# A change to a kernel

A Trainium2 kernel in Tile. Each change is traced through the code before it is run; then its result is given, and at the end why.

## The inputs

From the reference program:

~~~python
D_MODEL = 1024
BATCH = 1
SEQ = 512
DEPTH = 2
N_MEM = 256
GRID_W = 64
EPS = 1e-6
FOURIER_GROUPS = 4
FOURIER_GROUP_DIM = D_MODEL // 8
FOURIER_WIDTH = FOURIER_GROUPS * FOURIER_GROUP_DIM
NA_HEADS = 4
NA_HEAD_DIM = D_MODEL // 8
NA_WIDTH = NA_HEADS * NA_HEAD_DIM
NA_KH = 8
NA_KW = 16
AB_IN_WIDTH = FOURIER_WIDTH + 3 * NA_WIDTH
AB_OUT_WIDTH = FOURIER_WIDTH + NA_WIDTH
CONV_WIDTH = 3
XA_HEADS = 4
XA_HEAD_DIM = D_MODEL // XA_HEADS
D_FF = 2 * D_MODEL
N_EVEN = (DEPTH + 1) // 2
N_ODD = DEPTH // 2
DEPTH_2 = 1
RET_HEADS = 8
RET_DK = 64
RET_DV = 128
DN_HEADS = 8
DN_DK = 128
DN_DV = 128
CHUNK = 128
SHORT_CONV = 4
FFN_CONV = 3
D_FF_2 = 2816
ROPE_BASE = 10000.0
GN_EPS = 1e-5
RET_QK = RET_HEADS * RET_DK
RET_V = RET_HEADS * RET_DV
DN_QK = DN_HEADS * DN_DK
DN_V = DN_HEADS * DN_DV
SPLITS = (RET_QK, RET_QK, RET_V, RET_V, DN_QK, DN_QK, DN_V, DN_V, DN_HEADS, DN_HEADS, D_MODEL, D_MODEL)
D_IN = sum(SPLITS)
DN_CONV_CH = 2 * DN_QK + DN_V
def setup_inputs(seed=0):
    out = dict(first_inputs(seed))
    for name, value in second_inputs(seed + 1).items():
        if name != "x":
            out[name + "_2"] = value
    return out
def setup_inputs(seed=0):
    import zlib
    import numpy as np
    out = dict(_drawn_inputs(seed))
    spreads = {}
    factors = {'rpb': 8.0,
     'ffn_conv_b': 2.687,
     'ret_norm_g_2': 3.455,
     'dn_norm_g_2': 3.848,
     'ffn_conv_b_2': 8.0}
    for name, (base, spread) in spreads.items():
        noise = np.random.default_rng([zlib.crc32(name.encode()), seed]).standard_normal(out[name].shape)
        drawn = base * np.exp(spread * noise) if base else spread * noise
        out[name] = __import__('jax').numpy.asarray(drawn.astype(out[name].dtype))
    for name, factor in factors.items():
        out[name] = (out[name] * factor).astype(out[name].dtype)
    return out
~~~

## The kernel

This version passes the check below. Parts that the changes do not touch are left out, as marked.

~~~python
import math
from contextlib import ExitStack
import numpy as np
import concourse.bass as bass
import concourse.tile as tile
from concourse import mybir
F32 = mybir.dt.float32
F32R = mybir.dt.float32r
I32 = mybir.dt.int32
AF = mybir.ActivationFunctionType
ALU = mybir.AluOpType
AX = mybir.AxisListType
PSUM = bass.MemoryType.PSUM
PE = mybir.EngineType.PE
ACT = mybir.EngineType.Activation
DVE = mybir.EngineType.DVE
P = 128
T = 512
D = 1024
KD = D // P
AHEAD = 50
BOOST = 100
NEG = -1.0e30
SLOTS = 74
RETFILL = 103000
RLAG = 3
LAG = 2
XLAG = 1
EPS = 1e-6
GN_EPS = 1e-5
NEAR = [(0, 1), (0, 2), (1, 3), (2, 3)]
BIAS = [(0, 0), (1, 0), (2, 0), (0, 256)]
VECS = [
# ... lines 34 to 38 left out
VSIZE = {
# ... lines 40 to 44 left out
VOFF = {}
_o = 0
for _n, _ in VECS:
# ... lines 48 to 50 left out
NV = _o + 20
def host_layout(inp):
    f = {k: np.asarray(v) for k, v in inp.items()}
    A = {}
    def colb(W):
        K, N = W.shape
        return np.ascontiguousarray(W.reshape(K // P, P, N // P, P).transpose(2, 1, 0, 3).reshape(N // P, P, K))
    def rowb(W, kk):
        K, N = W.shape
        return np.ascontiguousarray(W.reshape(K // (P * kk), kk, P, N).transpose(0, 2, 1, 3).reshape(-1, P, kk * N))
# ... lines 61 to 64 left out
    for n, _ in VECS:
# ... lines 66 to 103 left out
    I = np.arange(P)
# ... lines 105 to 137 left out
    A["rope"] = np.ascontiguousarray(np.concatenate(
        [np.tile(np.cos(ang), (4, 1)), np.tile(np.sin(ang), (4, 1))], 1).astype(np.float32))
# ... lines 140 to 143 left out
class Net:
    def __init__(self, tc, A, ctx):
        self.tc, self.nc, self.A = tc, tc.nc, A
        nc = self.nc
        pool = lambda name, bufs, **k: ctx.enter_context(tc.tile_pool(name=name, bufs=bufs, **k))
# ... lines 149 to 157 left out
        self.pend = []
        self.clock = 0.0
        self.keys, self.values = ([], []), ([], [])
        self.born = {}
# ... lines 162 to 167 left out
    def u(self, s):
        self.n += 1
        return f"{s}_{self.n}"
    def v(self, name, i=0):
        o = VOFF[name] + i
        return self.vec[:, o:o + 1]
    def const(self, shape, name, dt=F32):
        return self.cp.tile(list(shape), dt, tag=name, name=name)
    def slot(self, shape=(P, T), name="u", dt=F32):
        return self.up.tile(list(shape), dt, tag="u", name=self.u(name))
    def mini(self, shape, tag, bufs=2):
        return self.mp.tile(list(shape), F32, tag=tag, name=self.u(tag), bufs=bufs)
    def bank(self, shape=(P, T), name="o"):
        return self.po.tile(list(shape), F32, tag="o", name=self.u(name))
    def gbank(self, name="g"):
        return self.pg.tile([P, T], F32, tag="g", name=self.u(name))
    def weight(self, src, n, parts=1):
        nc = self.nc
        with self.tc.high_priority(offset=AHEAD):
            raw = self.wp.tile([P, 1024], F32, tag="raw", name=self.u("raw"))
            hi = self.wp.tile([P, 1024], F32R, tag="hi", name=self.u("whi"))
            lo = self.wp.tile([P, 1024], F32R, tag="lo", name=self.u("wlo"))
            for i in range(parts):
                s = slice(i * n // parts, (i + 1) * n // parts)
                nc.sync.dma_start(raw[:, s], src[:, s])
                self.split(raw[:, s], hi[:, s], lo[:, s])
        return hi, lo
    def split(self, v, hi, lo):
        self.nc.scalar.activation(out=hi, in_=v, func=AF.Copy)
        self.nc.vector.tensor_tensor(out=lo, in0=v, in1=hi.bitcast(F32), op=ALU.subtract)
    def parts(self, v, shape=(P, T), name="s"):
        hi, lo = self.slot(shape, name, F32R), self.slot(shape, name, F32R)
        self.split(v, hi, lo)
        return hi, lo
    def scaled(self, ps, r):
        z = self.slot(name="z")
        self.nc.vector.tensor_tensor(out=z, in0=ps, in1=r, op=ALU.mult)
        return z
    def mm3(self, ps, a, b, start, stop):
        mm = self.nc.tensor.matmul
        mm(ps, a[0], b[0], start=start, stop=False)
        mm(ps, a[0], b[1], start=False, stop=False)
        mm(ps, a[1], b[0], start=False, stop=stop)
    def gemm(self, W, mt, xs, n=T, order=None):
        K = len(xs)
        order = order or range(K)
        ps = self.gbank()
        for c0 in range(0, K, 8):
            m = min(8, K - c0)
            hi, lo = self.weight(self.A[W][mt][:, c0 * P:(c0 + m) * P], m * P)
            for i in range(m):
                k = order[c0 + i]
                sl = slice((k - c0) * P, (k - c0 + 1) * P)
                self.mm3(ps[:, :n], (hi[:, sl], lo[:, sl]), xs[k], c0 + i == 0, c0 + i == K - 1)
                if i % 4 == 3:
                    self.flush()
                    yield 2600 * n // T
        return ps
    def begin(self, W, xs, order, cuts, count):
        out = []
        for mt in range(count):
# ... lines 229 to 238 left out
        return out
    def begun(self, b, xs, order, i):
        ps, hi, lo = b
        k = order[i]
        sl = slice(k * P, (k + 1) * P)
        self.mm3(ps, (hi[:, sl], lo[:, sl]), xs[k], i == 0, i == len(order) - 1)
    def resume(self, W, m, xs, order=None, begun=(), cut=0):
        if m >= len(begun):
            return (yield from self.gemm(W, m, xs))
        for i in range(cut, len(order)):
            self.begun(begun[m], xs, order, i)
        yield 650 * (len(order) - cut)
        return begun[m][0]
    @staticmethod
    def run(g):
        for _ in g:
            pass
# ... lines 256 to 279 left out
    def mix(*gs):
        gs = list(gs)
        while gs:
            for g in list(gs):
                c = next(g, None)
                if c is None:
                    gs.remove(g)
                else:
                    yield c
    def ripe(self, *keys, lag=5000):
        while any(k not in self.born or self.clock - self.born[k] < lag for k in keys):
            yield 2600
    def x_tile(self, h, g):
        nc = self.nc
        hi, lo = self.slot(name="xh", dt=F32R), self.slot(name="xl", dt=F32R)
        nc.scalar.activation(out=hi, in_=h, func=AF.Copy, scale=g)
        nc.vector.scalar_tensor_tensor(out=lo, in0=h, scalar=g, in1=hi.bitcast(F32), op0=ALU.mult, op1=ALU.subtract)
        return hi, lo
    def sq_acc(self, acc, h, scale=1.0):
        nc = self.nc
        n = h.shape[-1]
        sq = self.slot((P, n), "sq")
        nc.scalar.activation(out=sq, in_=h, func=AF.Square, scale=scale)
        if acc is None:
            return sq
        nc.vector.tensor_tensor(out=acc, in0=acc, in1=sq, op=ALU.add)
        return acc
    def rsqrt(self, x, out, y, w):
        nc = self.nc
        nc.scalar.activation(out=y, in_=x, func=AF.Ln)
        nc.scalar.activation(out=y, in_=y, func=AF.Exp, scale=-0.5)
        nc.scalar.activation(out=w, in_=y, func=AF.Square)
        nc.vector.scalar_tensor_tensor(out=w, in0=x, scalar=-0.5, in1=w, op0=ALU.mult, op1=ALU.mult)
        nc.vector.scalar_tensor_tensor(out=out, in0=w, scalar=1.5, in1=y, op0=ALU.add, op1=ALU.mult)
    def power(self, x, out):
        h = self.half[:, :, None] if len(x.shape) == 3 else self.half
        self.nc.gpsimd.tensor_tensor(out=out, in0=x, in1=h.to_broadcast(list(x.shape)), op=ALU.pow)
    def rstd(self, acc, n=T, div=D, eps=EPS):
        nc = self.nc
        ps = self.bank(name="ss")
        nc.tensor.matmul(ps[:, :n], self.ones, acc, start=True, stop=True)
        x, y, w = [self.slot((P, n), s) for s in "xyw"]
        nc.vector.tensor_scalar(out=x, in0=ps[:, :n], scalar1=1.0 / div, scalar2=eps, op0=ALU.mult, op1=ALU.add)
        out = self.slot((P, n), "r")
        self.rsqrt(x, out, y, w)
        return out
    def flush(self):
        now = [f for n, f in self.pend if n <= 1]
        self.pend = [(n - 1, f) for n, f in self.pend if n > 1]
        for f in now:
            f()
    def set_pend(self, acc, after=2):
        def f():
            self.r = self.rstd(acc)
        self.pend.append((after, f))
    def tok(self, row):
        nc = self.nc
        ps = self.bank((P, 4, P), "tk")
        for i in range(4):
            nc.tensor.transpose(ps[:, i, :], row[:, i * P:(i + 1) * P], self.ident)
        t = self.mini((P, 4), "tok")
        nc.vector.tensor_copy(t, ps[:, :, 0])
        return t
    @staticmethod
    def rows(ap):
        return ap.rearrange("p (c r) -> p r c", r=8)
    @staticmethod
    def cut(ap):
        return ap.rearrange("p (r c) -> p r c", r=8)
    def residual(self, W, xs, gname, gi, begun=(), order=None, cut=0, reorder=False):
        nc = self.nc
        x, acc = [], None
# ... lines 352 to 365 left out
    def by_tokens(self, W, xs, nt, kk, nn, out):
        ps = [[self.gbank("v") for _ in range(nn)] for _ in range(nt)]
        K = len(xs)
# ... lines 369 to 386 left out
        def squares():
            a = None
            for m in ms:
                a = self.sq_acc(a, m)
            acc.append(a)
        def rest():
            r = self.rstd(acc[0], 256)
            def tile(k):
                nc.vector.scalar_tensor_tensor(out=ms[k], in0=ms[k], scalar=self.v("mem_norm_g", k), in1=r, op0=ALU.mult, op1=ALU.mult)
                t = self.slot((P, 2, 256), "mm", F32R)
                self.split(ms[k], t[:, 0, :], t[:, 1, :])
                out.append((t[:, 0, :], t[:, 1, :]))
            for k in range(KD):
                self.pend.append((2 + k, lambda k=k: tile(k)))
# ... lines 401 to 403 left out
    def softmax(self, s, p, scale):
        nc = self.nc
        a = s.shape[1]
        mx, nm, sm, rs = [self.mini((P, a), f"{t}{a}", 4) for t in ("mx", "nm", "sm", "rs")]
        nc.vector.tensor_reduce(out=mx, in_=s, op=ALU.max, axis=AX.X)
        nc.vector.tensor_scalar(out=nm, in0=mx, scalar1=-scale, scalar2=None, op0=ALU.mult)
        for i in range(a):
            nc.scalar.activation(out=p[:, i, :], in_=s[:, i, :], func=AF.Exp, scale=scale, bias=nm[:, i:i + 1], accum_out=sm[:, i:i + 1])
        nc.vector.reciprocal(rs, sm)
        for i in range(a):
            nc.scalar.activation(out=p[:, i, :], in_=p[:, i, :], func=AF.Copy, scale=rs[:, i:i + 1])
    def start(self, qk):
# ... lines 416 to 421 left out
        raw = [self.wp.tile([P, 1024], F32, tag="raw", name=self.u("raw")) for _ in range(2)]
        hi = [self.wp.tile([P, 1024], F32R, tag="hi", name=self.u("whi")) for _ in range(2)]
        lo = [self.wp.tile([P, 1024], F32R, tag="lo", name=self.u("wlo")) for _ in range(2)]
        def load(i, s):
            nc.sync.dma_start(raw[i][:, s], A["w_qk"][4 * i][:, s])
        parts = [slice(0, 256), slice(256, 512), slice(512, 1024)]
# ... lines 428 to 453 left out
        qk[0] = [self.parts(z) for z in [self.scaled(p, self.r) for p in ps]]
# ... lines 455 to 457 left out
        zf, vs, qk, mids = [], [], {}, []
        order = [4, 5, 6, 7, 0, 1, 2, 3]
        def project(hd):
            out = []
            for i in (hd, 4 + hd):
                ps = yield from self.gemm("w_qk", i, self.x)
                out.append(self.scaled(ps, self.r))
            qk[hd] = [self.parts(z) for z in out]
            self.born["na", hd] = self.clock
        def values():
            rt = self.tok(self.r)
            pv = []
            yield from self.by_tokens("w_v", self.x, 4, 2, 1, pv)
            for t in range(4):
                hi, lo = self.slot(name="vh", dt=F32R), self.slot(name="vl", dt=F32R)
                s = rt[:, t:t + 1]
                with self.tc.high_priority(offset=AHEAD):
                    nc.scalar.activation(out=hi, in_=pv[t][0], func=AF.Copy, scale=s)
                    nc.vector.scalar_tensor_tensor(out=lo, in0=pv[t][0], scalar=s, in1=hi.bitcast(F32), op0=ALU.mult, op1=ALU.subtract)
                vs.append((hi, lo))
        def folded(g):
            ps = yield from self.gemm("w_zf", g, self.x)
            z = self.scaled(ps, self.r)
            e = self.slot((P, 2, 256), "eo")
            for i, op in ((0, ALU.add), (1, ALU.subtract)):
                nc.vector.tensor_tensor(out=e[:, i, 1:4], in0=z[:, 1:4], in1=z[:, 7:4:-1], op=op)
                nc.vector.tensor_tensor(out=e[:, i, 4:], in0=z[:, 8:260], in1=z[:, 511:259:-1], op=op)
            nc.vector.tensor_copy(e[:, 0, 0:1], z[:, 0:1])
            nc.vector.memset(e[:, 1, 0:1], 0.0)
            nc.vector.tensor_copy(mids[0][:, g, 0:1], z[:, 4:5])
            zf.append(e)
# ... lines 489 to 529 left out
        def enter(hd):
            bias = []
            for o, n in ((0, 512), (512, 384), (896, 384)):
                bias.append(self.slot((P, n), "bias"))
                nc.sync.dma_start(bias[-1], A["rpbias"][hd][:, o:o + n])
            heads[hd] = (bias, [], [], {})
        def score(hd, t):
            if t == 1 and hd < 3:
                enter(hd + 1)
            bias, _, _, ps = heads[hd]
            q, k = qk[hd]
            a, b = NEAR[t]
            n = P * (b - a + 1)
            s = self.bank((P, n), "s")
            sl = slice(t * P, (t + 1) * P)
            kk = slice(a * P, (b + 1) * P)
            self.mm3(s, (q[0][:, sl], q[1][:, sl]), (k[0][:, kk], k[1][:, kk]), True, True)
            p = self.slot((P, 1, n), "p")
            i, o = BIAS[t]
            nc.vector.scalar_tensor_tensor(out=p[:, 0, :], in0=s, scalar=P ** -0.5, in1=bias[i][:, o:o + n], op0=ALU.mult, op1=ALU.add)
            self.softmax(p, p, 1.0)
            ps[t] = p[:, 0, :]
        def turn(hd, t):
            _, pth, ptl, ps = heads[hd]
            for x in (pth, ptl):
                while t == 0 and len(x) < 4:
                    x.append(self.slot(name="pt", dt=F32R))
            a, b = NEAR[t]
            pt = self.bank((P, b - a + 1, P), "pt")
            sl = slice(t * P, (t + 1) * P)
            for i in range(b - a + 1):
                nc.tensor.transpose(pt[:, i, :], ps[t][:, i * P:(i + 1) * P], self.ident)
            for i in range(b - a + 1):
                self.split(pt[:, i, :], pth[a + i][:, sl], ptl[a + i][:, sl])
        def apply(hd):
            _, pth, ptl, _ = heads[hd]
            o = self.bank()
            b = slice(hd * P, (hd + 1) * P)
            for kt, q0, q1 in ((0, 0, 2), (3, 2, 4), (1, 0, 3), (2, 1, 4)):
                r = slice(q0 * P, q1 * P)
                self.mm3(o[:, r], (vs[kt][0][:, b], vs[kt][1][:, b]), (pth[kt][:, r], ptl[kt][:, r]), kt == 0, kt == 2)
            ys[4 + hd] = self.parts(o)
# ... lines 572 to 587 left out
        with self.tc.high_priority(offset=5 * AHEAD):
# ... lines 589 to 592 left out
        for _ in range(2):
            next(f)
        self.run(s)
        for _ in range(2):
# ... lines 597 to 600 left out
    def memory_keys(self, l):
        assert len(self.mem) == KD
        for m in range(KD):
            ps = yield from self.gemm(f"xa_wk{l}", m, self.mem, 256)
            t = self.slot((P, 2, 256), "k", F32R)
            self.split(ps[:, :256], t[:, 0, :], t[:, 1, :])
            self.keys[l].append((t[:, 0, :], t[:, 1, :]))
    def memory_values(self, l):
        pv = []
        yield from self.by_tokens(f"xa_wv{l}", self.mem, 2, 1, 2, pv)
        for i in range(4):
            self.values[l].append(self.parts(pv[i // 2][i % 2]))
# ... lines 613 to 615 left out
        ks, vs = self.keys[l], self.values[l]
        def query(hd):
            q = []
            for e in range(2):
                ps = yield from self.gemm(f"xa_wq{l}", 2 * hd + e, self.x)
                q.append(self.parts(self.scaled(ps, self.r)))
            qs[hd] = q
        heads = {}
        def score(hd, t2):
            if t2 == 0:
                heads[hd] = ([self.slot(name="pth", dt=F32R) for _ in range(2)], [self.slot(name="ptl", dt=F32R) for _ in range(2)], {})
            s = self.bank((P, 2, 256), "s")
            q = qs[hd]
            for tt in range(2):
                sl = slice((2 * t2 + tt) * P, (2 * t2 + tt + 1) * P)
                for e in range(2):
                    self.mm3(s[:, tt, :], (q[e][0][:, sl], q[e][1][:, sl]), ks[2 * hd + e], e == 0, e == 1)
            p = self.slot((P, 2, 256), "p")
            self.softmax(s, p, 1.0 / 16.0)
            heads[hd][2][t2] = p
        def turn(hd, t2):
            pth, ptl, ps = heads[hd]
            pt = self.bank((P, 2, 2, P), "pt")
            for tt in range(2):
                for i in range(2):
                    nc.tensor.transpose(pt[:, i, tt, :], ps[t2][:, tt, i * P:(i + 1) * P], self.ident)
            s2 = slice(2 * t2 * P, (2 * t2 + 2) * P)
            for i in range(2):
                self.split(pt[:, i].rearrange("p a b -> p (a b)"), pth[i][:, s2], ptl[i][:, s2])
        def apply(hd):
            pth, ptl, _ = heads[hd]
            for e in range(2):
                o = self.bank()
                n, b = divmod(2 * hd + e, 4)
                b = slice(b * P, (b + 1) * P)
                for i in range(2):
                    v = vs[2 * i + n]
                    self.mm3(o, (v[0][:, b], v[1][:, b]), (pth[i], ptl[i]), i == 0, i == 1)
                ys[2 * hd + e] = self.parts(o)
# ... lines 655 to 672 left out
        def fill():
            yield from query(1)
            yield from self.memory_values(l)
            yield from query(2)
            yield from query(3)
            begun.extend((yield from self.begin(f"xa_wo{l}", ys, order, (4, 6), 2)))
# ... lines 679 to 683 left out
    def taps(self, z, n, w, i, step, b=None):
        nc = self.nc
        g = self.slot(name="cv")
        c = n - 1
        if b is None:
            nc.scalar.activation(out=g, in_=z[:, c:T + c], func=AF.Copy, scale=self.v(w, i + c * step))
        else:
            nc.scalar.activation(out=g, in_=z[:, c:T + c], func=AF.Identity, scale=self.v(w, i + c * step), bias=b)
        for k in range(n - 1):
            nc.vector.scalar_tensor_tensor(out=g, in0=z[:, k:T + k], scalar=self.v(w, i + k * step), in1=g, op0=ALU.mult, op1=ALU.add)
        return g
    def padded(self, left, right):
        nc = self.nc
        z = self.zp.tile([P, T + left + right], F32, tag="zp", name=self.u("zp"))
        if left:
            nc.gpsimd.memset(z[:, 0:left], 0.0)
        if right:
            nc.gpsimd.memset(z[:, T + left:], 0.0)
        return z
# ... lines 703 to 741 left out
    def block1(self, stop=None):
# ... lines 743 to 755 left out
        self.ffn(1)
    def residual_between(self, W, xs):
        nc = self.nc
        gg = self.const((P, KD), "gg")
# ... lines 760 to 770 left out
        def f():
            p1, p2 = self.bank(name="ss"), self.bank(name="ss")
            nc.tensor.matmul(p1, self.ones, acc, start=True, stop=True)
            nc.tensor.matmul(p2, self.ones, accg, start=True, stop=True)
            x1, x, y, w = [self.slot(name=s) for s in ("x1", "x", "y", "w")]
            nc.vector.tensor_scalar(out=x1, in0=p1, scalar1=1.0 / D, scalar2=EPS, op0=ALU.mult, op1=ALU.add)
            nc.vector.tensor_scalar(out=y, in0=x1, scalar1=EPS, scalar2=None, op0=ALU.mult)
            nc.vector.scalar_tensor_tensor(out=x, in0=p2, scalar=1.0 / D, in1=y, op0=ALU.mult, op1=ALU.add)
            self.r = self.slot(name="r")
            self.rsqrt(x, self.r, y, w)
            def first():
                self.rf = self.slot(name="rf")
                y, w = self.slot(name="y"), self.slot(name="w")
                self.rsqrt(x1, self.rf, y, w)
            self.pend.append((7, first))
        self.pend.append((2, f))
    def delta_scalars(self):
        nc, A = self.nc, self.A
        S = lambda n: self.const((P, 4, 8), n)
# ... lines 790 to 831 left out
        pr = self.bank((P, 4, P), "pr")
# ... lines 833 to 846 left out
        self.aside = self.dp.tile([KD, P, T], F32, tag="aside", name="aside")
# ... lines 848 to 850 left out
    def delta(self, ys):
# ... lines 852 to 855 left out
        sl = lambda c: slice(c * P, (c + 1) * P)
        S = lambda n: self.const((P, 8, 4), n)
# ... lines 858 to 861 left out
        out1 = [self.dp.tile([P, T], F32, tag=f"out{g}", name=f"out{g}") for g in range(2)]
        out2 = self.dp.tile([P, 32, 32], F32, tag="back", name="back")
        def channel(mt, name, h, to):
            ps = yield from self.gemm("w_dqkv", mt, self.x)
            z = self.padded(3, 0)
            nc.vector.tensor_tensor(out=z[:, 3:], in0=ps, in1=self.r, op=ALU.mult)
            g = self.taps(z, 4, "dn_conv_w_2", mt, 24)
            nc.scalar.activation(out=g, in_=g, func=AF.Silu)
            to[h] = g
            self.born[name, h] = self.clock
        def scalars():
            self.born["ba"] = yield from self.gemm("w_ba", 0, self.x)
        def key(h):
            yield from channel(8 + h, "k", h, ks)
        def query_value(h):
            yield from channel(h, "q", h, qs)
            yield from channel(16 + h, "v", h, vts)
        def gate(h):
            ps = yield from self.gemm("w_dz", h, self.x)
            z = self.scaled(ps, self.r)
            nc.scalar.activation(out=z, in_=z, func=AF.Silu)
            dzs[h] = z
            self.born["dz", h] = self.clock
        def early():
            yield from self.delta_scalars()
            def decay(h):
                ps = self.bank((P, 4, P), "lt")
                pf = ps.rearrange("p a b -> p (a b)")
                r = self.identr[:, h:h + 1].to_broadcast([P, P])
                nc.tensor.matmul(pf, r, self.grh, start=True, stop=False)
                nc.tensor.matmul(pf, r, self.grl, start=False, stop=False)
                nc.tensor.matmul(ps, self.identr, self.maskr[:, None, :].to_broadcast([P, 4, P]), start=False, stop=True)
                lt[h] = full("lt")
                for c in C4:
                    nc.scalar.activation(out=lt[h][:, c, :], in_=ps[:, c, :], func=AF.Exp, bias=self.ng[:, c, h:h + 1])
            def product(h):
                ps = self.bank((P, 4, P), "kk")
                for c in C4:
                    nc.tensor.matmul(ps[:, c, :], ks[h][:, sl(c)], ks[h][:, sl(c)], start=True, stop=True)
                cn[h] = full("cn")
                nc.vector.tensor_tensor(out=cn[h], in0=ps, in1=lt[h], op=ALU.mult)
                dg = full("dg")
                nc.vector.tensor_tensor(out=dg, in0=ps, in1=self.ident[:, None, :].to_broadcast([P, 4, P]), op=ALU.mult)
                nc.vector.tensor_reduce(out=ss[:, h, :], in_=dg, op=ALU.add, axis=AX.X)
            def lengths(b):
                x = self.mini((P, 2, 4), "sx")
                nc.vector.tensor_scalar(out=x, in0=ss[:, b], scalar1=EPS, scalar2=None, op0=ALU.add)
                self.power(x, rk[:, b])
                nc.vector.tensor_tensor(out=rinv[:, b], in0=x, in1=rk[:, b], op=ALU.mult)
                nc.vector.tensor_tensor(out=x, in0=rk[:, b], in1=rk[:, b], op=ALU.mult)
                nc.vector.scalar_tensor_tensor(out=ns[:, b], in0=x, scalar=-1.0, in1=self.beta[:, :, b].rearrange("p c h -> p h c"), op0=ALU.mult, op1=ALU.mult)
            def compact(h):
                g = h // 4
                if h % 4 == 0:
                    uc[g] = self.slot((P, 4, 4, 32), "uc")
                nc.gpsimd.tensor_tensor(out=cn[h], in0=cn[h], in1=ns[:, h, :, None].to_broadcast([P, 4, P]), op=ALU.mult)
                for r in range(4):
                    s = slice(32 * r, 32 * r + 32)
                    nc.scalar.activation(out=uc[g][s, h % 4], in_=cn[h][s, :, s], func=AF.Copy)
                if h % 4 == 3:
                    nc.gpsimd.dma_start(out1[g], uc[g].rearrange("p h c i -> p (h c i)"))
                    d = out1[g].rearrange("(r j) (q i) -> r q j i", r=4, i=32)
                    for r in range(4):
                        nc.gpsimd.dma_start(inst[32 * r + 16 * g:32 * r + 16 * g + 16], d[r])
            for i in range(12):
                if i < 8 and i % 2 == 0:
                    decay(i)
                    decay(i + 1)
                if 1 <= i < 9:
                    yield from self.ripe(("k", i - 1), lag=7000)
                    product(i - 1)
                if i % 2 and 3 <= i < 11:
                    lengths(slice(i - 3, i - 1))
                if i >= 4:
                    compact(i - 4)
                yield None
        def blocks():
            for _ in range(5):
                yield None
            yield 2600
            nc.gpsimd.memset(inst.rearrange("p a b -> p (a b)")[:, ::33], 1.0)
            for k in range(1, 31):
                n = 31 - k
# ... lines 945 to 947 left out
                if k % 2 == 0:
                    yield None
            nc.gpsimd.dma_start(out2, inst)
            for g in range(2):
                uc[g] = self.slot((P, 16, 32), "uc")
                for r in range(4):
                    o = 32 * r + 16 * g
                    (nc.gpsimd, nc.sync)[g].dma_start(uc[g][32 * r:32 * r + 32], out2[o:o + 16].rearrange("q j i -> j q i"))
        def prep(p):
            hs = (2 * p, 2 * p + 1)
            sq = self.mini((P, 2, 4), "sq")
            for e, h in enumerate(hs):
                yield from self.ripe(("q", h))
                ps = self.bank((P, 4, P), "kq")
                for c in C4:
                    nc.tensor.matmul(ps[:, c, :], ks[h][:, sl(c)], qs[h][:, sl(c)], start=True, stop=True)
                at[h] = full("at")
                nc.vector.tensor_tensor(out=at[h], in0=ps, in1=lt[h], op=ALU.mult)
                yield None
                ps = self.bank((P, 4, P), "tq")
                for c in C4:
                    nc.tensor.transpose(ps[:, c, :], qs[h][:, sl(c)], self.ident)
                junk = full("junk")
                for c in C4:
                    nc.scalar.activation(out=junk[:, c, :], in_=ps[:, c, :], func=AF.Square, accum_out=sq[:, e, c:c + 1])
                yield None
                yield from self.ripe(("v", h))
                ps = self.bank((P, 4, P), "tv")
                for c in C4:
                    nc.tensor.transpose(ps[:, c, :], vts[h][:, sl(c)], self.ident)
                vt[h] = full("vt")
                nc.vector.tensor_tensor(out=vt[h], in0=ps, in1=rinv[:, h, :, None].to_broadcast([P, 4, P]), op=ALU.mult)
                yield None
            nc.vector.tensor_scalar(out=sq, in0=sq, scalar1=EPS, scalar2=None, op0=ALU.add)
            b = slice(2 * p, 2 * p + 2)
            self.power(sq, rq[:, b])
            nc.vector.tensor_scalar(out=rq[:, b], in0=rq[:, b], scalar1=P ** -0.5, scalar2=None, op0=ALU.mult)
        def keys(p):
            for h in (2 * p, 2 * p + 1):
                ps = self.bank((P, 4, P), "tk")
                for c in C4:
                    nc.tensor.transpose(ps[:, c, :], ks[h][:, sl(c)], self.ident)
                kt[h] = full("kt")
                nc.vector.tensor_tensor(out=kt[h], in0=ps, in1=self.dec[:, :, h:h + 1].to_broadcast([P, 4, P]), op=ALU.mult)
                yield None
        def corners(g):
            hs = range(4 * g, 4 * g + 4)
            dd = {}
            def each(fn, post):
                for h in hs:
                    ps = self.bank((P, 4, P), "iv")
                    for c in C4:
                        fn(ps[:, c, :], h, c)
                    post(ps, h)
                    if h % 2:
                        yield 600
# ... lines 1004 to 1008 left out
            def back(ps, h, c):
                nc.tensor.transpose(ps, uu[h][:, c, :], self.ident)
            def put(ps, h):
                dd[h] = full("dd")
                nc.scalar.activation(out=dd[h], in_=ps, func=AF.Copy)
            yield from each(back, put)
            for b in (32, 64):
                los = range(0, P, 2 * b)
                def corner(ps, h, c):
                    for o in los:
                        nc.tensor.matmul(ps[o + b:o + 2 * b, o:o + b], cn[h][o:o + b, c, o + b:o + 2 * b], dd[h][o:o + b, c, o:o + b], start=True, stop=True)
                def take(t, los, low):
                    def f(ps, h):
                        for o in los:
                            r, q = slice(o + b, o + 2 * b), slice(o, o + b)
                            if not low:
                                r, q = q, r
                            nc.scalar.activation(out=t[h][r, :, q], in_=ps[r, :, q], func=AF.Copy)
                    return f
                def fin(ps, h, c):
                    for o in los:
                        nc.tensor.matmul(ps[o:o + b, o + b:o + 2 * b], dd[h][o + b:o + 2 * b, c, o:o + b], uu[h][o + b:o + 2 * b, c, o + b:o + 2 * b], start=True, stop=True)
                def low(ps, h, c):
                    nc.tensor.matmul(ps[b:2 * b, 0:b], uu[h][b:2 * b, c, b:2 * b], dd[h][b:2 * b, c, 0:b], start=True, stop=True)
                yield from each(corner, take(dd, los, True))
                yield from each(fin, take(uu, los, False))
                if b == 32:
                    yield from each(low, take(dd, (0,), True))
        def chunks(p):
            hs = (2 * p, 2 * p + 1)
            oo = [full("oo") for e in range(2)]
            st = [None, None]
            for c in C4:
                pk, rr, pv, vn = [None] * 2, [None] * 2, [None] * 2, [None] * 2
                for e, h in enumerate(hs):
                    if c == 0:
                        rr[e] = vt[h][:, 0, :]
                        continue
                    pk[e] = self.bank((P, 2, P), "pk")
                    nc.tensor.matmul(pk[e][:, 0, :], ks[h][:, sl(c)], st[e], start=True, stop=True)
                    nc.tensor.matmul(pk[e][:, 1, :], qs[h][:, sl(c)], st[e], start=True, stop=True)
                    nc.vector.scalar_tensor_tensor(out=vt[h][:, c, :], in0=pk[e][:, 0, :], scalar=self.neg_eg[:, c, h:h + 1], in1=vt[h][:, c, :], op0=ALU.mult, op1=ALU.add)
                    nc.scalar.activation(out=oo[e][:, c, :], in_=pk[e][:, 1, :], func=AF.Copy, scale=self.eg[:, c, h:h + 1])
                    rr[e] = vt[h][:, c, :]
                if c:
                    yield None
                for e, h in enumerate(hs):
                    pv[e] = self.bank((P, P), "pv")
                    nc.tensor.matmul(pv[e], uu[h][:, c, :], rr[e], start=True, stop=True)
                    vn[e] = self.mini((P, P), f"vn{e}")
                    nc.vector.tensor_scalar(out=vn[e], in0=pv[e], scalar1=ns[:, h, c:c + 1], scalar2=-1.0, op0=ALU.mult, op1=ALU.mult)
                yield None
                for e, h in enumerate(hs):
                    ps = self.bank((P, 2, P), "po")
                    if c < 3:
                        nc.tensor.matmul(ps[:, 0, :], kt[h][:, c, :], vn[e], start=True, stop=True)
                    nc.tensor.matmul(ps[:, 1, :], at[h][:, c, :], vn[e], start=True, stop=True)
                    if c < 3:
                        new = self.mini((P, P), f"st{e}")
                        if c == 0:
                            nc.vector.tensor_copy(new, ps[:, 0, :])
                        else:
                            nc.vector.scalar_tensor_tensor(out=new, in0=st[e], scalar=self.d[:, c, h:h + 1], in1=ps[:, 0, :], op0=ALU.mult, op1=ALU.add)
                        st[e] = new
                    if c == 0:
                        nc.scalar.activation(out=oo[e][:, 0, :], in_=ps[:, 1, :], func=AF.Copy)
                    else:
                        nc.vector.tensor_tensor(out=oo[e][:, c, :], in0=oo[e][:, c, :], in1=ps[:, 1, :], op=ALU.add)
                yield None
            ms, rn = [self.mini((P, 2, 4), n) for n in ("ms", "rn")]
            junk = full("junk")
            b = slice(2 * p, 2 * p + 2)
            for e in range(2):
                for c in C4:
                    nc.scalar.activation(out=junk[:, c, :], in_=oo[e][:, c, :], func=AF.Square, accum_out=ms[:, e, c:c + 1])
            nc.vector.tensor_tensor(out=ms, in0=ms, in1=rq[:, b], op=ALU.mult)
            nc.vector.tensor_tensor(out=ms, in0=ms, in1=rq[:, b], op=ALU.mult)
# ... lines 1086 to 1088 left out
            for e in range(2):
                nc.vector.tensor_tensor(out=oo[e], in0=oo[e], in1=rn[:, e, :, None].to_broadcast([P, 4, P]), op=ALU.mult)
            done[p] = oo
        done = {}
        def finish(p):
            oo = done[p]
            for e, h in enumerate((2 * p, 2 * p + 1)):
                yield from self.ripe(("dz", h), lag=2600)
                ps = self.bank((P, 4, P), "ot")
                for c in C4:
                    nc.tensor.transpose(ps[:, c, :], oo[e][:, c, :], self.ident)
                y = self.slot(name="yd")
                nc.vector.scalar_tensor_tensor(out=y, in0=ps.rearrange("p a b -> p (a b)"), scalar=self.v("dn_norm_g_2"), in1=dzs[h], op0=ALU.mult, op1=ALU.mult)
                raw[h] = y
            if p > 1:
                for h in list(raw):
                    ys[h] = self.parts(raw.pop(h))
        raw = {}
        def both(a, b):
            gs = [a, b]
            while gs:
                for g in list(gs):
                    for s in g:
                        if s is not None:
                            yield s
                            continue
                        break
                    else:
                        gs.remove(g)
                yield None
        def late():
            chain = lambda *gs: (c for g in gs for c in g)
            yield from both(blocks(), chain(prep(0), prep(1), keys(0)))
            yield 16000
            for g in range(2):
                yield from corners(g)
            for p in range(4):
                more = [keys(p + 1)] if p < 3 else []
                if p > 0:
                    more.insert(0, chain([None] * 3, finish(p - 1)))
                if p in (1, 2):
                    more.insert(0, prep(p + 1))
                yield from both(chunks(p), chain(*more))
            yield 14000
            yield from finish(3)
        fill = [scalars()] + [key(h) for h in range(8)] + [query_value(h) for h in range(3)] + [gate(h) for h in range(4)] + [query_value(3)]
        for p in range(4):
            if p > 1:
                fill += [gate(h) for h in (2 * p, 2 * p + 1)]
            if p < 2:
                fill += [query_value(h) for h in (2 * p + 4, 2 * p + 5)]
        return early, late, fill
    def retention(self, ys):
        nc, A = self.nc, self.A
        qk, vs, sg, shared = {}, {}, {}, {}
        def project(g):
            if g == 0:
                shared["rope"] = [self.slot(name="rope") for _ in range(2)]
                for a in range(2):
                    nc.gpsimd.dma_start(shared["rope"][a], A["rope"][:, a * T:(a + 1) * T])
                    nc.vector.tensor_tensor(out=shared["rope"][a], in0=shared["rope"][a], in1=self.r, op=ALU.mult)
                shared["rt"] = self.tok(self.r)
            rope = shared["rope"]
            for a in range(2):
                p1 = yield from self.gemm("w_rqk", 4 * a + 2 * g, self.x)
                p2 = yield from self.gemm("w_rqk", 4 * a + 2 * g + 1, self.x)
                xs = []
                for (u1, u2, op) in ((0, 1, ALU.subtract), (1, 0, ALU.add)):
                    t1, t2 = self.slot(name="t1"), self.slot(name="t2")
                    nc.vector.tensor_tensor(out=t1, in0=p1, in1=rope[u1], op=ALU.mult)
                    nc.vector.tensor_tensor(out=t2, in0=p2, in1=rope[u2], op=ALU.mult)
                    nc.vector.tensor_tensor(out=t1, in0=t1, in1=t2, op=op)
                    xs.append(t1)
                for pr in range(2):
                    t = self.slot(name="qk")
                    for hh in range(2):
                        for s in range(2):
                            src = (2 * pr + hh) * 32
                            dst = hh * 64 + s * 32
                            nc.gpsimd.dma_start(t[dst:dst + 32, :], xs[s][src:src + 32, :])
                    qk[g, a, pr] = t
            self.born["qk", g] = self.clock
        def values(g):
            rt = shared["rt"]
            pv = []
            yield from self.by_tokens(f"w_rv{g}", self.x, 4, 2, 1, pv)
            vs[g] = []
            for t in range(4):
                v = self.slot((P, 4, P), "v")
                nc.scalar.activation(out=v, in_=pv[t][0].rearrange("p (a b) -> p a b", a=4), func=AF.Copy, scale=rt[:, t:t + 1])
                m = self.mini((P, 4), "mu")
                nc.vector.tensor_reduce(out=m, in_=v, op=ALU.add, axis=AX.X)
                nc.vector.tensor_scalar(out=m, in0=m, scalar1=1.0 / P, scalar2=None, op0=ALU.mult)
                nc.vector.tensor_tensor(out=v, in0=v, in1=m[:, :, None].to_broadcast([P, 4, P]), op=ALU.subtract)
                vs[g].append(v)
            self.born["rv", g] = self.clock
        def gate(h):
            ps = yield from self.gemm("w_rg", h, self.x)
            z = self.scaled(ps, self.r)
            nc.scalar.activation(out=z, in_=z, func=AF.Silu)
            sg[h] = z
            self.born["rg", h] = self.clock
        def side():
            dt, pp, oo, rest = {}, {}, {}, []
            def decay(h):
                dt[h] = self.slot(name="dt")
                nc.gpsimd.dma_start(dt[h], A["decay"][h])
            def score(h, t):
                g, pr, b = h // 4, h % 4 // 2, 64 * (h % 2)
                q, k = qk[g, 0, pr], qk[g, 1, pr]
                n = T - t * P
                s = self.bank(name="sc")
                nc.tensor.matmul(s[:, :n], k[b:b + 64, t * P:(t + 1) * P], q[b:b + 64, t * P:], start=True, stop=True)
                p = self.slot((P, n), "p")
                nc.vector.tensor_tensor(out=p, in0=s[:, :n], in1=dt[h][:, :n], op=ALU.mult)
                pp[h, t] = p
            def apply(h, t):
                if t == 0:
                    oo[h] = self.bank()
                nc.tensor.matmul(oo[h][:, t * P:], vs[h // 4][t][:, h % 4, :], pp.pop((h, t)), start=t == 0, stop=t == 3)
            def norm(h):
                osb = self.slot(name="osb")
                nc.vector.tensor_copy(osb, oo.pop(h))
                sq = self.slot(name="sq")
                nc.scalar.activation(out=sq, in_=osb, func=AF.Square)
                def scale():
                    rn = self.rstd(sq, T, P, GN_EPS)
                    nc.vector.tensor_tensor(out=osb, in0=osb, in1=rn, op=ALU.mult)
                    return iter(())
                def fin():
                    yield from self.ripe(("rg", h), lag=0)
                    nc.vector.scalar_tensor_tensor(out=osb, in0=osb, scalar=self.v("ret_norm_g_2", h), in1=sg[h], op0=ALU.mult, op1=ALU.mult)
                    ys[h] = self.parts(osb)
                rest.append([2, scale])
                rest.append([4, fin])
            decay(0)
            for u in range(32 + RLAG):
                h, t = divmod(u, 4)
                if u < 32:
                    if t == 0:
                        yield from self.ripe(("qk", h // 4), lag=9000)
                        if h < 7:
                            decay(h + 1)
                    score(h, t)
                if u >= RLAG:
                    h, t = divmod(u - RLAG, 4)
                    yield from self.ripe(("rv", h // 4))
                    apply(h, t)
                    if t == 3:
                        norm(h)
                yield None
                for x in list(rest):
                    x[0] -= 1
                    if x[0] == 0:
                        yield from x[1]()
                        rest.remove(x)
            while rest:
                yield 2600
                yield from rest.pop(0)[1]()
        return project, values, gate, side
    def sigmoid_gate(self, Wg, m):
        nc = self.nc
        pg = yield from self.gemm(Wg, m, self.x)
        z = self.scaled(pg, self.r)
        nc.scalar.activation(out=z, in_=z, func=AF.Sigmoid)
        return z
    def block2(self, stop=None):
        nc = self.nc
        chain = lambda *gs: (c for g in gs for c in g)
        yd, yr, td = [None] * 8, [None] * 8, [None] * 8
        early, late, fill = self.delta(yd)
        project, values, gate, side = self.retention(yr)
        zs = {}
        def sigmoid(W, m):
            ps = yield from self.gemm(W, m, self.x)
            z = self.scaled(ps, self.r)
            nc.scalar.activation(out=z, in_=z, func=AF.Sigmoid)
            zs[W, m] = z
        order, begun = list(range(KD)), []
        def start(W, xs, cuts, count):
            begun[:] = yield from self.begin(W, xs, order, cuts, count)
        f = chain(*fill, project(0), sigmoid("w_gd", 0), values(0), *[sigmoid("w_gd", m) for m in range(1, 8)], gate(0), gate(1), gate(2), start("w_dbr", yd, (6,), 2))
        self.weave(early(), f, w=1500)
        self.weave(late(), f, w=2200)
        self.run(f)
        for m in range(KD):
            ps = yield from self.resume("w_dbr", m, yd, order, begun, 6)
            td[m] = zs.pop(("w_gd", m))
            nc.vector.tensor_tensor(out=td[m], in0=td[m], in1=ps, op=ALU.mult)
        if stop == "2gd":
# ... lines 1279 to 1284 left out
        for m in range(KD):
            self.h[m] = self.slot(name="h")
            nc.gpsimd.dma_start(self.h[m], self.aside[m])
        for m in range(KD):
            ps = yield from self.resume("w_rbr", m, yr, order, begun, 7)
            z = zs.pop(("w_gr", m))
            nc.vector.tensor_tensor(out=z, in0=z, in1=ps, op=ALU.mult)
            nc.vector.tensor_tensor(out=z, in0=z, in1=td[m], op=ALU.add)
            ms.append(self.parts(z))
        yield from self.residual("w_o2", ms, "g_ffn_2", 0)
        if stop == "2h":
            return self.dump()
        hs = []
        for m in range(22):
            ab = []
            for a in range(2):
# ... lines 1301 to 1303 left out
                nc.vector.tensor_tensor(out=z[:, 2:], in0=ps, in1=self.r, op=ALU.mult)
                ab.append(self.taps(z, 3, "ffn_conv_w_2", i, 44, self.v("ffn_conv_b_2", i)))
                if a == 0:
                    nc.scalar.activation(out=ab[0], in_=ab[0], func=AF.Silu)
            nc.vector.tensor_tensor(out=ab[0], in0=ab[0], in1=ab[1], op=ALU.mult)
            hs.append(self.parts(ab[0]))
        yield from self.end("w_dn2", hs)
    def end(self, W, xs):
        nc = self.nc
        acc = None
        for m in range(KD - 1):
            ps = yield from self.gemm(W, m, xs)
            nc.vector.tensor_tensor(out=self.h[m], in0=self.h[m], in1=ps, op=ALU.add)
            acc = self.sq_acc(acc, self.h[m])
            nc.scalar.activation(out=self.h[m], in_=self.h[m], func=AF.Copy, scale=self.v("g_final_2", m))
        h = self.h[KD - 1]
        w = [self.weight(self.A[W][KD - 1][:, c:min(c + 1024, len(xs) * P)], min(1024, len(xs) * P - c)) for c in range(0, len(xs) * P, 1024)]
        ss = [self.bank((P, 2), "ss") for _ in range(2)]
        def norm(hf, ps):
            b = slice(256 * hf, 256 * hf + 256)
            nc.vector.tensor_tensor(out=h[:, b], in0=h[:, b], in1=ps[:, :256], op=ALU.add)
            sq = self.slot((P, 256), "sq")
            nc.scalar.activation(out=sq, in_=h[:, b], func=AF.Square)
            nc.scalar.activation(out=h[:, b], in_=h[:, b], func=AF.Copy, scale=self.v("g_final_2", KD - 1))
            yield
            for t in range(2):
                nc.tensor.matmul(ss[hf][:, t:t + 1], sq[:, t * P:t * P + P], self.ones[:, 0:1], start=False, stop=t == 1)
            x, r = self.mini((P, 2), "lx"), self.mini((P, 2), "lr")
            nc.vector.tensor_scalar(out=x, in0=ss[hf], scalar1=1.0 / D, scalar2=EPS, op0=ALU.mult, op1=ALU.add)
            self.power(x, r)
            dg = self.slot((P, 2, P), "dg")
            nc.vector.tensor_tensor(out=dg, in0=r[:, :, None].to_broadcast([P, 2, P]), in1=self.ident[:, None, :].to_broadcast([P, 2, P]), op=ALU.mult)
            yield
            rb = self.bank((P, 2, P), "rb")
            nc.tensor.matmul(rb, self.ones, dg, start=True, stop=True)
            for m in range(0, KD, 2):
                y = self.slot((P, 2, 256), "y")
                for i in range(2):
                    nc.vector.tensor_tensor(out=y[:, i, :], in0=self.h[m + i][:, b], in1=rb.rearrange("p a b -> p (a b)"), op=ALU.mult)
                nc.sync.dma_start(self.A["out"][m:m + 2, :, b].rearrange("m p t -> p m t"), y)
        first = iter(())
        for hf in range(2):
            b = slice(256 * hf, 256 * hf + 256)
            ps = self.gbank()
            for k in range(len(xs)):
                hi, lo = w[k // 8]
                sl = slice(k % 8 * P, k % 8 * P + P)
                self.mm3(ps[:, :256], (hi[:, sl], lo[:, sl]), (xs[k][0][:, b], xs[k][1][:, b]), k == 0, k == len(xs) - 1)
                if k == 7 and hf == 0:
                    for t in range(4):
                        nc.tensor.matmul(ss[t // 2][:, t % 2:t % 2 + 1], acc[:, t * P:t * P + P], self.ones[:, 0:1], start=t % 2 == 0, stop=False)
                if k % 7 == 6:
                    next(first, None)
# ... lines 1357 to 1360 left out
    def dump(self):
        while self.pend:
            self.flush()
        for k in range(KD):
            self.nc.sync.dma_start(self.A["out"][k], self.h[k])
def build(tc, A, stop=None):
    with ExitStack() as ctx:
        ctx.enter_context(tc.manual_schedule(engines={PE}))
        net = Net(tc, A, ctx)
        net.block1(stop)
        if stop is None or stop.startswith("2"):
            net.run(net.block2(stop))
        else:
            net.dump()
def kernel(**inputs):
    import concourse.bacc as _bacc
    from concourse.bass_utils import run_bass_kernel_spmd as _run
    arrays = host_layout(inputs)
    nc = _bacc.Bacc("TRN2", target_bir_lowering=False, num_devices=1)
    A = {n: nc.dram_tensor(n, a.shape, mybir.dt.from_np(a.dtype), kind="ExternalInput").ap() for n, a in arrays.items()}
    A["out"] = nc.dram_tensor("out", (KD, P, T), F32, kind="ExternalOutput").ap()
    with tile.TileContext(nc) as tc:
        build(tc, A)
    r = _run(nc, [arrays], core_ids=[0])
    return np.ascontiguousarray(r.results[0]["out"].reshape(D, T).T.reshape(1, T, D))
~~~

## The check

Each version is built for the chip and then run in the instruction-level simulator with its race detector on. The run must end, and the outputs must be finite and agree with the reference within bounds. A version can fail by a data race, a semaphore race, a deadlock, NaN or inf, wrong values, a read of memory that it has not written, or a refusal by the build. The simulator fills memory that was never written with NaN and refuses most reads of bytes that still belong to an earlier tile. Tile gives a tile its slot at its first write; tiles of one tag take their slots in the order in which the code first writes them, while other ready work may be reordered; a deadlock over slots is found when the kernel is built.

## Change 1, to the kernel above

~~~diff
--- before.py
+++ after.py
@@ -1158,16 +1158,23 @@
                     nc.vector.tensor_tensor(out=t1, in0=p1, in1=rope[u1], op=ALU.mult)
                     nc.vector.tensor_tensor(out=t2, in0=p2, in1=rope[u2], op=ALU.mult)
                     nc.vector.tensor_tensor(out=t1, in0=t1, in1=t2, op=op)
-                    xs.append(t1)
-                for pr in range(2):
-                    t = self.slot(name="qk")
-                    for hh in range(2):
-                        for s in range(2):
-                            src = (2 * pr + hh) * 32
-                            dst = hh * 64 + s * 32
-                            nc.gpsimd.dma_start(t[dst:dst + 32, :], xs[s][src:src + 32, :])
-                    qk[g, a, pr] = t
-            self.born["qk", g] = self.clock
+                    xs.append(self.parts(t1))
+                for hh in range(4):
+                    self.pend.append((2 + hh, lambda a=a, hh=hh, xs=xs: stack(g, a, hh, xs)))
+        def stack(g, a, hh, xs):
+            t = self.slot(name="qk", dt=F32R)
+            h = 4 * g + hh
+            to = [(t, 0, hh % 2), (t, 64, 1 - hh % 2)]
+            if a == 1:
+                if hh % 2 == 0:
+                    qk[h, 2] = qk[h + 1, 2] = self.slot(name="kl", dt=F32R)
+                to = [(t, 0, 0), (t, 64, 0), (qk[h, 2], 64 * (hh % 2), 1)]
+            for u, dst, part in to:
+                for s in range(2):
+                    nc.sync.dma_start(u[dst + 32 * s:dst + 32 * s + 32, :], xs[s][part][32 * hh:32 * hh + 32, :])
+            qk[h, a] = t
+            if a == 1 and hh == 3:
+                self.born["qk", g] = self.clock
         def values(g):
             rt = shared["rt"]
             pv = []
@@ -1180,7 +1187,7 @@
                 nc.vector.tensor_reduce(out=m, in_=v, op=ALU.add, axis=AX.X)
                 nc.vector.tensor_scalar(out=m, in0=m, scalar1=1.0 / P, scalar2=None, op0=ALU.mult)
                 nc.vector.tensor_tensor(out=v, in0=v, in1=m[:, :, None].to_broadcast([P, 4, P]), op=ALU.subtract)
-                vs[g].append(v)
+                vs[g].append(v if t == 3 else self.parts(v, (P, 4, P)))
             self.born["rv", g] = self.clock
         def gate(h):
             ps = yield from self.gemm("w_rg", h, self.x)
@@ -1194,18 +1201,25 @@
                 dt[h] = self.slot(name="dt")
                 nc.gpsimd.dma_start(dt[h], A["decay"][h])
             def score(h, t):
-                g, pr, b = h // 4, h % 4 // 2, 64 * (h % 2)
-                q, k = qk[g, 0, pr], qk[g, 1, pr]
+                q, k, kl = qk[h, 0], qk[h, 1], qk[h, 2]
+                b = slice(64 * (h % 2), 64 * (h % 2) + 64)
                 n = T - t * P
-                s = self.bank(name="sc")
-                nc.tensor.matmul(s[:, :n], k[b:b + 64, t * P:(t + 1) * P], q[b:b + 64, t * P:], start=True, stop=True)
+                o = min(t * P, T - 256)
+                s = self.bank((P, T - o), "sc")
+                ts = slice(t * P, (t + 1) * P)
+                nc.tensor.matmul(s, k[:, ts], q[:, o:], start=True, stop=False)
+                nc.tensor.matmul(s, kl[b, ts], q[b, o:], start=False, stop=True)
                 p = self.slot((P, n), "p")
-                nc.vector.tensor_tensor(out=p, in0=s[:, :n], in1=dt[h][:, :n], op=ALU.mult)
-                pp[h, t] = p
+                nc.vector.tensor_tensor(out=p, in0=s[:, t * P - o:], in1=dt[h][:, :n], op=ALU.mult)
+                pp[h, t] = p if t == 3 else self.parts(p, (P, n))
             def apply(h, t):
                 if t == 0:
                     oo[h] = self.bank()
-                nc.tensor.matmul(oo[h][:, t * P:], vs[h // 4][t][:, h % 4, :], pp.pop((h, t)), start=t == 0, stop=t == 3)
+                v, p, to = vs[h // 4][t], pp.pop((h, t)), oo[h][:, t * P:]
+                if t < 3:
+                    self.mm3(to, [x[:, h % 4, :] for x in v], p, t == 0, False)
+                else:
+                    nc.tensor.matmul(to, v[:, h % 4, :], p, start=False, stop=True)
             def norm(h):
                 osb = self.slot(name="osb")
                 nc.vector.tensor_copy(osb, oo.pop(h))
~~~

### Trace

1. The hunks in order.
- `project`: `xs` now holds `self.parts(t1)` pairs (F32R, tag "u"); the stacking leaves `project` and enters `self.pend` with delays 2 to 5.
- New `stack`: one [128, 512] F32R tile per head and per `a`, a shared `kl` tile per head pair, DMAs on `nc.sync`, keys `qk[h, 0..2]`, `born["qk", g]` set at the last call.
- `values`: `v` is split into hi/lo for t < 3.
- `score`: two accumulating F32R matmuls into a bank of width `T - o`; `p` split for t < 3.
- `apply`: `mm3` for t < 3, one fp32 matmul for t = 3, all into `oo[h]`.

2. Does the stacking give the right sum? `xs[s][part]` is half s, part 0 hi, part 1 lo; head hh owns rows 32·hh to 32·hh+32. For a = 0, `to = [(t, 0, hh % 2), (t, 64, 1 - hh % 2)]`: even head has q hi in rows 0:64 and lo in 64:128, odd head has lo in 0:64 and hi in 64:128. For a = 1, `t` holds k hi twice, and `kl` holds lo of the even head in 0:64, lo of the odd head in 64:128. `matmul(s, k[:, ts], q[:, o:])` contracts 128 rows: kh·qh + kh·ql in either order. With `b = slice(64 * (h % 2), ...)`: h = 0 reads `kl[0:64]`, `q[0:64]` = hi; h = 1 reads `kl[64:128]`, `q[64:128]` = hi. That adds kl·qh. The three terms are those of `mm3`; both operands start at the same partition, 0 or 64.

3. Are names defined and bytes written before reads? Delays 2, 3, 4, 5 make `flush` call hh = 0..3 in order, so `qk[h + 1, 2]` is set by the even call before the odd call uses it. The lambda binds `a`, `hh`, `xs`; `g` is the argument of `project`. Old key `(g, a, pr)` is replaced in its one printed reader. a = 0 calls are queued two gemms (four flushes) before a = 1 calls, so they fire first. `born["qk", g]` is set at a = 1, hh = 3, and `ripe(("qk", h // 4), lag=9000)` holds `score` until then. All four 32-row blocks of each `t` and `kl` are written by then. `ripe` yields until some filler flushes; for g = 0, the gemms of `sigmoid("w_gd", ...)` follow `project(0)`, two flushes each. The placement of `project(1)` and `weave` are left out.

4. Are the DMAs legal? Source and destination are both F32R tiles. The Trainium skill, "DMA: Bandwidth & Descriptors", states that a cast during DMA is possible only from the GpSimd queue, and that a float32r source is read as float32, so a float32r destination always casts. Here `t = self.slot(name="qk", dt=F32R)` and `self.slot(name="kl", dt=F32R)` are float32r destinations, and the transfer is `nc.sync.dma_start(u[dst + 32 * s:...], xs[s][part][...])`. No `bitcast(F32)` stands on `u`. The source dtype as read is float32, the destination float32r: a cast, on the SP queue, which is HWDGE. The same page says these restrictions are enforced at build time. The old line used `nc.gpsimd.dma_start` on F32 tiles; the diff changes both queue and dtype. The printed `nc.sync` DMAs elsewhere write `raw` (F32), `bias`, `uc` and `out`, none of them F32R, so no line of the kernel contradicts the rule. The first `stack(0, 0, 0, xs)` call, two flushes after the second q gemm of `project(0)`, traces a DMA that the build refuses.

5. The score columns. t = 0: n = 512, o = 0, read `s[:, 0:]`. t = 1: n = 384, o = 128, width 384, offset 0. t = 2: n = 256, o = 256, offset 0. t = 3: n = 128, o = min(384, 256) = 256, width 256, `s[:, 128:]` is queries 384:512, 128 columns against `dt[h][:, :128]`. Shapes agree and each output fits in one bank of 512 fp32. The first matmul has `start=True` over all of `s`, the second adds on the same columns.

6. Two PE writes to one bank. The second matmul has 64 contraction rows at partition 0 or 64, the first uses the full array. The Trainium skill, "PSUM — Partial Sum Buffer", warns of writes into one bank from different row tiles of one tiling mode. Within one `s` there is one full-array matmul and one 64-row matmul whose rows overlap it, not two disjoint row tiles; the `kl` matmuls of even and odd heads go to separate `self.bank` tiles. A conflict report is possible here but would come only in simulation, after step 4.

7. The group in `apply`. t = 0: `mm3(..., True, False)` starts on `oo[h][:, 0:]`, all 512 columns, setting every bit. t = 1 and 2 add three terms each on columns 128: and 256:. t = 3 adds fp32 `v[:, h % 4, :]` times fp32 `p` on 384: with `stop=True`. `vs[g][t]` is a pair for t < 3 and a tile for t = 3, matching `pp[h, t]`; operand dtypes agree within each matmul. No other `start=True` lands in that bank, since `s` is a different live tile.

8. Slots of tag "u", `SLOTS = 74`. Per group: before, 4 qk tiles and 4 v tiles, 8 live. After, 8 stacked tiles, 2 `kl`, and 3·2 + 1 = 7 v tiles, 17 live, plus 4 transient parts per `a` and two tiles per pending `p` with t < 3 over `RLAG = 3` steps. Group 0's 17 stay live through `late()`, beside the eight `zs` gates and the delta tiles. The total cannot be formed, as `full`, `weave` and `__init__` are left out; a slot deadlock at build is possible. It would be found when scheduling at exit of the `TileContext`, no earlier than the DMA's operands are seen.

9. Neighbours and removed waits. The new SP DMAs share the queue with weight loads; each waits on the ScalarE/VectorE split, which depends on gemms already issued, so no cycle follows from data alone. The removed GpSimd DMAs carried no manual semaphore; Tile derives the waits from tile access. In the new calls `split` writes F32R by ScalarE and VectorE from SBUF, with 2-D or 3-D shapes equal on both sides.

10. Weighing. The arithmetic, indices and accumulation flags close. Step 4 is independent of schedule and is met at the first `stack` call; the slot deadlock of step 8 and the bank question of step 6 are only possible and come later. The forecast is a refusal by the build of the casting DMA on the sync queue.

Verdict before the run: the build refuses it (chance of passing: 22 in 100).

### Result

The version was refused by the build.

~~~text
ValueError: only gpsimd can initiate dmas that cast (dtypes that differ, or float32r to float32r), but attempted to cast in_=AP(tensor=Tile(name='s_2203_11888', shape=VecI64([128, 512]), dtype=dt.float32r, base_partition=0, manual_sbuf_range=None, manual_base_name=None, donated_from=None), offset=0, ap=[[512, 32], [1, 512]], const_val=None, runtime_checks=(), dep_tracking_offset=None) to out=AP(tensor=Tile(name='qk_2217_11940', shape=VecI64([128, 512]), dtype=dt.float32r, base_partition=0, manual_sbuf_range=None, manual_base_name=None, donated_from=None), offset=0, ap=[[512, 32], [1, 512]], const_val=None, runtime_checks=(), dep_tracking_offset=None)
  line 223, in gemm: self.flush()
  line 330, in flush: f()
  line 1163, in <lambda>: self.pend.append((2 + hh, lambda a=a, hh=hh, xs=xs: stack(g, a, hh, xs)))
  line 1174, in stack: nc.sync.dma_start(u[dst + 32 * s:dst + 32 * s + 32, :], xs[s][part][32 * hh:32 * hh + 32, :])
~~~

## Trying a fix

Step 4 found this fault: the message's `in_` is a float32r half from `self.parts(t1)`, `out` the float32r `qk` tile, 32 rows of 512, at line 1174. Keeping both float32r, the repair can issue this cast from GpSimd; no other printed sync DMA writes F32R.

~~~diff
--- before.py
+++ after.py
@@ -1172,5 +1172,5 @@
             for u, dst, part in to:
                 for s in range(2):
-                    nc.sync.dma_start(u[dst + 32 * s:dst + 32 * s + 32, :], xs[s][part][32 * hh:32 * hh + 32, :])
+                    nc.gpsimd.dma_start(u[dst + 32 * s:dst + 32 * s + 32, :], xs[s][part][32 * hh:32 * hh + 32, :])
             qk[h, a] = t
             if a == 1 and hh == 3:
~~~

The message names GpSimd as the one queue that may cast float32r to float32r, and both halves were already rounded by `split`, so the values survive. GpSimd now issues 40 stacking DMAs per group where the kernel before the change issued 16. A second fault may still show: 17 live tiles per group instead of 8 within `SLOTS = 74`, or `project(1)` lacking later flushes. Those rest on left-out lines; a pass is more likely than not. Chance of passing: 66 in 100.

The patched version passed the check.

The pass confirms that the float32r tiles and stacking can stay when GpSimd issues the copies; the patched version was not run on a chip. The patch cures the fault for the check and gives up only the move to the sync queue. The forecast's doubts about slots and later flushes, which rested on left-out lines, did not come true. No printed line needs the same mend.

## Why change 1 failed

The deciding rule is the build's: only GpSimd may start a DMA that casts, and float32r to float32r counts as one. The Trainium skill, "DMA: Bandwidth & Descriptors", gives the ground: a float32r source is read as float32, so a float32r destination always casts. Before the change the copies ran between F32 tiles, and on `nc.gpsimd`, so either side of the rule was met.

On a chip. The build refuses this version, so no program exists and nothing reaches a chip.

The trace in hindsight. The forecast was right, and step 4 decided it.

Step 3 rested on left-out lines for the placement of `project(1)` and for `weave`. Step 8 could not form the slot total without `full`, `weave` and `__init__`.

The refusal came while tracing, so the failing version was never scheduled or simulated. The patched version was, with the same stacked tiles and the same `score`. Its pass settles for the check the slot doubt of step 8 and the bank question of step 6: neither stopped it.

To carry over. When a change moves a DMA to the sync or scalar queue, or retypes its tiles, check the dtypes of both sides. A DMA casts when its source and destination dtypes differ, and a float32r source is read as float32, so a float32r destination counts as a cast even from a float32r source. Only the GpSimd queue may cast.
